# Routing steps on the vector engine batched per wait, and the first half of the one-hot row marking moved to the pool engine

A Trainium2 kernel in raw Bass, reviewed for correctness before it was run.

## The reference

~~~python
import math
import jax
import jax.numpy as jnp
from jax import lax
import numpy as np
D_MODEL = 2048
BATCH = 1
SEQ = 256
DEPTH = 1
GLA_HEADS = 4
GLA_DK = 256
GLA_DV = 512
GLA_GATE_RANK = 16
GLA_GATE_TEMP = 16.0
GLA_CHUNK = 64
DSA_HEADS = 16
DSA_HEAD_DIM = 128
IDX_HEADS = 16
IDX_DIM = 64
DSA_TOPK = 256
DSA_QBLOCK = 128
MEM_LEN = 256
XATTN_HEADS = 4
XATTN_HEAD_DIM = D_MODEL // XATTN_HEADS
PEER_HEADS = 8
PEER_NKEYS = 128
PEER_NEXPERTS = PEER_NKEYS * PEER_NKEYS
PEER_KEY_DIM = 256
PEER_HALF = PEER_KEY_DIM // 2
PEER_TOPK = 16
PEER_BLOCK = 64
ROPE_THETA = 10000.0
RMS_EPS = 1e-6
IN_WIDTHS = (
    GLA_HEADS * GLA_DK,
    GLA_HEADS * GLA_DK,
    GLA_HEADS * GLA_DV,
    GLA_HEADS * GLA_DV,
    GLA_GATE_RANK,
    DSA_HEADS * DSA_HEAD_DIM,
    DSA_HEAD_DIM,
    DSA_HEAD_DIM,
    IDX_HEADS * IDX_DIM,
    IDX_DIM,
    IDX_HEADS,
    D_MODEL,
    D_MODEL,
)
IN_DIM = sum(IN_WIDTHS)
kernel_name = "hybrid_gla_dsa_peer_block"
def rms_norm(x, g):
    xf = x.astype(jnp.float32)
    y = xf * lax.rsqrt(jnp.mean(xf * xf, axis=-1, keepdims=True) + RMS_EPS)
    return (y * g.astype(jnp.float32)).astype(x.dtype)
def rope(x, pos):
    d = x.shape[-1]
    inv = ROPE_THETA ** (-jnp.arange(0, d, 2, dtype=jnp.float32) / d)
    ang = pos.astype(jnp.float32)[..., None] * inv
    cos = jnp.cos(ang)[:, :, None, :]
    sin = jnp.sin(ang)[:, :, None, :]
    xf = x.astype(jnp.float32)
    x1, x2 = xf[..., : d // 2], xf[..., d // 2:]
    out = jnp.concatenate([x1 * cos - x2 * sin, x2 * cos + x1 * sin], axis=-1)
    return out.astype(x.dtype)
def split_cols(p):
    points, acc = [], 0
    for w in IN_WIDTHS[:-1]:
        acc += w
        points.append(acc)
    return jnp.split(p, points, axis=-1)
def gla_chunked(q, k, v, log_a):
    B, S, H, dk = q.shape
    dv = v.shape[-1]
    C = GLA_CHUNK
    nc = S // C
    def to_chunks(t):
        return t.astype(jnp.float32).reshape(B, nc, C, H, -1).transpose(1, 0, 3, 2, 4)
    qc = to_chunks(q * (dk ** -0.5))
    kc, vc, gc = to_chunks(k), to_chunks(v), to_chunks(log_a)
    causal = jnp.tril(jnp.ones((C, C), dtype=bool))[None, None, :, :, None]
    def step(state, inp):
        qb, kb, vb, gb = inp
        b = jnp.cumsum(gb, axis=2)
        o_inter = jnp.einsum('bhcd,bhde->bhce', qb * jnp.exp(b), state)
        diff = jnp.where(causal, b[:, :, :, None, :] - b[:, :, None, :, :], -jnp.inf)
        attn = jnp.einsum('bhijd,bhjd->bhij', qb[:, :, :, None, :] * jnp.exp(diff), kb)
        o_intra = jnp.einsum('bhij,bhje->bhie', attn, vb)
        b_last = b[:, :, -1:, :]
        new_state = jnp.exp(b_last[:, :, 0, :])[..., None] * state + jnp.einsum(
            'bhjd,bhje->bhde', kb * jnp.exp(b_last - b), vb)
        return new_state, o_inter + o_intra
    s0 = jnp.zeros((B, H, dk, dv), jnp.float32)
    _, o = lax.scan(step, s0, (qc, kc, vc, gc))
    return o.transpose(1, 0, 3, 2, 4).reshape(B, S, H, dv).astype(q.dtype)
def dsa_attention(q, k, v, q_idx, k_idx, w_idx):
    B, S, H, dh = q.shape
    topk = min(DSA_TOPK, S // 4)
    QB = DSA_QBLOCK
    nblk = S // QB
    key_pos = jnp.arange(S)
    scale = dh ** -0.5
    def block(i):
        t0 = i * QB
        q_b = lax.dynamic_slice_in_dim(q, t0, QB, axis=1)
        qi_b = lax.dynamic_slice_in_dim(q_idx, t0, QB, axis=1)
        w_b = lax.dynamic_slice_in_dim(w_idx, t0, QB, axis=1)
        t_pos = t0 + jnp.arange(QB)
        s_idx = jnp.einsum('bqhd,bsd->bqhs', qi_b, k_idx).astype(jnp.float32) * (IDX_DIM ** -0.5)
        score = jnp.einsum('bqhs,bqh->bqs', jax.nn.relu(s_idx),
                           w_b.astype(jnp.float32)) * (IDX_HEADS ** -0.5)
        visible = key_pos[None, :] <= t_pos[:, None]
        score = jnp.where(visible[None], score, -jnp.inf)
        _, sel = lax.top_k(score, topk)
        k_sel = jax.vmap(lambda kk, ii: kk[ii])(k, sel)
        v_sel = jax.vmap(lambda vv, ii: vv[ii])(v, sel)
        valid = sel <= t_pos[None, :, None]
        logits = jnp.einsum('bqhd,bqkd->bhqk', q_b, k_sel).astype(jnp.float32) * scale
        logits = jnp.where(valid[:, None], logits, -jnp.inf)
        p = jax.nn.softmax(logits, axis=-1).astype(v.dtype)
        return jnp.einsum('bhqk,bqkd->bqhd', p, v_sel)
    out = lax.map(block, jnp.arange(nblk))
    return out.transpose(1, 0, 2, 3, 4).reshape(B, S, H, dh)
def memory_cross_attention(hn, memn, wq, wk, wv, wo):
    B, S, _ = hn.shape
    M = memn.shape[1]
    q = (hn @ wq).reshape(B, S, XATTN_HEADS, XATTN_HEAD_DIM)
    k = (memn @ wk).reshape(B, M, XATTN_HEADS, XATTN_HEAD_DIM)
    v = (memn @ wv).reshape(B, M, XATTN_HEADS, XATTN_HEAD_DIM)
    logits = jnp.einsum('bshd,bmhd->bhsm', q, k).astype(jnp.float32) * (XATTN_HEAD_DIM ** -0.5)
    p = jax.nn.softmax(logits, axis=-1).astype(v.dtype)
    o = jnp.einsum('bhsm,bmhd->bshd', p, v).reshape(B, S, XATTN_HEADS * XATTN_HEAD_DIM)
    return o @ wo
def peer_ffn(xn, wq, sub_keys, u_tab, v_tab):
    B, S, D = xn.shape
    q = (xn @ wq).reshape(B, S, PEER_HEADS, 2, PEER_HALF)
    s = jnp.einsum('bshpd,hpnd->bshpn', q, sub_keys).astype(jnp.float32)
    top_v, top_i = lax.top_k(s, PEER_TOPK)
    cand = (top_v[..., 0, :, None] + top_v[..., 1, None, :]).reshape(B, S, PEER_HEADS, PEER_TOPK * PEER_TOPK)
    cand_v, cand_i = lax.top_k(cand, PEER_TOPK)
    i1 = jnp.take_along_axis(top_i[..., 0, :], cand_i // PEER_TOPK, axis=-1)
    i2 = jnp.take_along_axis(top_i[..., 1, :], cand_i % PEER_TOPK, axis=-1)
    experts = i1 * PEER_NKEYS + i2
    gates = jax.nn.softmax(cand_v, axis=-1).astype(xn.dtype)
    T = B * S
    nb = T // PEER_BLOCK
    x_b = xn.reshape(nb, PEER_BLOCK, D)
    e_b = experts.reshape(nb, PEER_BLOCK, PEER_HEADS * PEER_TOPK)
    g_b = gates.reshape(nb, PEER_BLOCK, PEER_HEADS * PEER_TOPK)
    def block(args):
        xb, eb, gb = args
        act = jax.nn.gelu(jnp.einsum('td,tkd->tk', xb, u_tab[eb]))
        return jnp.einsum('tk,tkd->td', gb * act, v_tab[eb])
    out = lax.map(block, (x_b, e_b, g_b))
    return out.reshape(B, S, D)
def setup_inputs(seed: int = 0) -> dict:
    key = jax.random.key(seed)
    ks = jax.random.split(key, 24)
    f32 = jnp.float32
    D = D_MODEL
    L = DEPTH
    def nrm(k, shape, scale):
        return jax.random.normal(k, shape, f32) * scale
    def gain(k, shape):
        return 1.0 + 0.02 * jax.random.normal(k, shape, f32)
    return {
        "x": nrm(ks[0], (BATCH, SEQ, D), 1.0),
        "mem": nrm(ks[1], (BATCH, MEM_LEN, D), 1.0),
        "positions": jnp.broadcast_to(jnp.arange(SEQ, dtype=jnp.int32), (BATCH, SEQ)),
        "norm_mix_g": gain(ks[2], (L, D)),
        "w_in": nrm(ks[3], (L, D, IN_DIM), D ** -0.5),
        "gla_gate_w2": nrm(ks[4], (L, GLA_GATE_RANK, GLA_HEADS * GLA_DK), GLA_GATE_RANK ** -0.5),
        "gla_gate_b": nrm(ks[5], (L, GLA_HEADS * GLA_DK), 0.1),
        "gla_head_norm_g": gain(ks[6], (L, GLA_HEADS, GLA_DV)),
        "w_proj_gla": nrm(ks[7], (L, GLA_HEADS * GLA_DV, D), (GLA_HEADS * GLA_DV) ** -0.5),
        "w_proj_dsa": nrm(ks[8], (L, DSA_HEADS * DSA_HEAD_DIM, D), (DSA_HEADS * DSA_HEAD_DIM) ** -0.5),
        "w_out": nrm(ks[9], (L, D, D), D ** -0.5),
        "norm_x_g": gain(ks[10], (L, D)),
        "norm_mem_g": gain(ks[11], (L, D)),
        "w_xq": nrm(ks[12], (L, D, XATTN_HEADS * XATTN_HEAD_DIM), D ** -0.5),
        "w_xk": nrm(ks[13], (L, D, XATTN_HEADS * XATTN_HEAD_DIM), D ** -0.5),
        "w_xv": nrm(ks[14], (L, D, XATTN_HEADS * XATTN_HEAD_DIM), D ** -0.5),
        "w_xo": nrm(ks[15], (L, XATTN_HEADS * XATTN_HEAD_DIM, D), (XATTN_HEADS * XATTN_HEAD_DIM) ** -0.5),
        "norm_ffn_g": gain(ks[16], (L, D)),
        "peer_wq": nrm(ks[17], (L, D, PEER_HEADS * PEER_KEY_DIM), D ** -0.5),
        "peer_sub_keys": nrm(ks[18], (L, PEER_HEADS, 2, PEER_NKEYS, PEER_HALF), PEER_HALF ** -0.5),
        "peer_u": nrm(ks[19], (L, PEER_NEXPERTS, D), D ** -0.5),
        "peer_v": nrm(ks[20], (L, PEER_NEXPERTS, D), 0.5),
        "norm_final_g": gain(ks[21], (D,)),
    }
def reference(x, mem, positions, norm_mix_g, w_in, gla_gate_w2, gla_gate_b, gla_head_norm_g,
              w_proj_gla, w_proj_dsa, w_out, norm_x_g, norm_mem_g, w_xq, w_xk, w_xv, w_xo,
              norm_ffn_g, peer_wq, peer_sub_keys, peer_u, peer_v, norm_final_g):
    B, S, D = x.shape
    h = x
    for l in range(DEPTH):
        a = rms_norm(h, norm_mix_g[l])
        (g_q, g_k, g_v, g_r, g_low, d_q, d_k, d_v, i_q, i_k, i_w, gate_a, gate_b) = split_cols(a @ w_in[l])
        log_a = jax.nn.log_sigmoid((g_low @ gla_gate_w2[l] + gla_gate_b[l]).astype(jnp.float32)) / GLA_GATE_TEMP
        o_a = gla_chunked(g_q.reshape(B, S, GLA_HEADS, GLA_DK),
                          g_k.reshape(B, S, GLA_HEADS, GLA_DK),
                          g_v.reshape(B, S, GLA_HEADS, GLA_DV),
                          log_a.reshape(B, S, GLA_HEADS, GLA_DK))
        o_a = rms_norm(o_a, gla_head_norm_g[l]).reshape(B, S, GLA_HEADS * GLA_DV) * jax.nn.silu(g_r)
        y_a = o_a @ w_proj_gla[l]
        q_b = rope(d_q.reshape(B, S, DSA_HEADS, DSA_HEAD_DIM), positions)
        k_b = rope(d_k[:, :, None, :], positions)[:, :, 0, :]
        qi = rope(i_q.reshape(B, S, IDX_HEADS, IDX_DIM), positions)
        ki = rope(i_k[:, :, None, :], positions)[:, :, 0, :]
        o_b = dsa_attention(q_b, k_b, d_v, qi, ki, i_w).reshape(B, S, DSA_HEADS * DSA_HEAD_DIM)
        y_b = o_b @ w_proj_dsa[l]
        merged = jax.nn.sigmoid(gate_a) * y_a + jax.nn.sigmoid(gate_b) * y_b
        h = h + merged @ w_out[l]
        h = h + memory_cross_attention(rms_norm(h, norm_x_g[l]), rms_norm(mem, norm_mem_g[l]),
                                       w_xq[l], w_xk[l], w_xv[l], w_xo[l])
        h = h + peer_ffn(rms_norm(h, norm_ffn_g[l]), peer_wq[l], peer_sub_keys[l], peer_u[l], peer_v[l])
    return rms_norm(h, norm_final_g)
_drawn_inputs = setup_inputs
def setup_inputs(seed=0):
    import zlib
    import numpy as np
    out = dict(_drawn_inputs(seed))
    spreads = {}
    factors = {'gla_head_norm_g': 2.787,
     'norm_x_g': 4.819,
     'norm_mem_g': 3.886,
     'norm_final_g': 7.622,
     'norm_ffn_g': 5.867}
    for name, (base, spread) in spreads.items():
        noise = np.random.default_rng([zlib.crc32(name.encode()), seed]).standard_normal(out[name].shape)
        drawn = base * np.exp(spread * noise) if base else spread * noise
        out[name] = jnp.asarray(drawn.astype(out[name].dtype))
    for name, factor in factors.items():
        out[name] = (out[name] * factor).astype(out[name].dtype)
    return out
~~~

## The kernel before

This version passed the check below.

Parts that the change does not touch are left out, as marked.

~~~python
from contextlib import ExitStack, contextmanager
import numpy as np
import concourse.bass as bass
from concourse import mybir
F32 = mybir.dt.float32
F32R = mybir.dt.float32r
I32 = mybir.dt.int32
U32 = mybir.dt.uint32
ALU = mybir.AluOpType
ACT = mybir.ActivationFunctionType
AX = mybir.AxisListType
P = 128
T = 256
TT = T // P
D = 2048
KT = D // P
CH = 256
UQ = 4
UK = KT // UQ
EPS = 1e-6
GLA_H, DK, DV, RANK = 4, 256, 512, 16
GATE_TEMP = 16.0
DSA_H, DH, IDX_H, IDX_D = 16, 128, 16, 64
TOPK = min(256, T // 4)
XH, XD = 4, D // 4
PEER_H, NKEYS, PTOP = 8, 128, 16
GROUPS = TT * PEER_H
RING = 8
BATCH = 4
VCOLS = D // 2
PLACES = 8
SPREAD = 16
COL = {}
# ... lines 34 to 39 left out
IN_DIM = _at
IQ = 0
DQ = IQ + 2
GB = DQ + 4
GL = GB + 8
GA = GL + 12
XK = GA + 8
WO = XK + 4
XV = WO + 4
XQ = XV + 4
XO = XQ + 4
PQ = XO + 4
END = PQ + 4
LEVELS = (64, 32, 16, 8, 4, 2, 1)
C_IDENT = 0
C_MASK = P
C_COLS = C_MASK + P * len(LEVELS)
C_IOTA = C_COLS + 8
C_END = C_IOTA + NKEYS
INV_D, SGN_D, INV_I, SGN_I, EPSC = range(C_COLS, C_COLS + 5)
G_MIX, G_X, G_MEM, G_FFN, G_HEAD, G_BIAS, G_ROWS = 0, 16, 32, 48, 64, 80, 88
# ... lines 61 to 63 left out
ROUND = 1.5 * 2.0 ** 23
PI = 3.1415925
HIDDEN = -1.0e38
TAKEN = -3.0e38
NEG = -1.0e30
def constants():
    c = np.zeros((P, C_END), np.float32)
    c[:, C_IDENT:C_IDENT + P] = np.eye(P, dtype=np.float32)
    j, i = np.arange(P)[:, None], np.arange(P)[None, :]
    for n, m in enumerate(LEVELS):
        c[:, C_MASK + n * P:C_MASK + (n + 1) * P] = (j // (2 * m) == i // (2 * m)) & (j % (2 * m) < m) & (i % (2 * m) >= m)
    for d, inv, sgn in ((DH, INV_D, SGN_D), (IDX_D, INV_I, SGN_I)):
        freq = np.float32(10000.0) ** (-np.arange(0, d, 2, dtype=np.float32) / np.float32(d))
        k = np.arange(P) % d
        c[:, inv] = freq[k % (d // 2)]
        c[:, sgn] = np.where(k < d // 2, -1.0, 1.0)
    c[:, EPSC] = EPS
    c[:, C_IOTA:] = np.arange(NKEYS, dtype=np.float32)
    return c
class Chain:
    def __init__(self, eng, sem, apart):
        self.eng, self.sem, self.apart, self.base, self.n = eng, sem, apart, 0, 0
    def __call__(self, ins):
        ins.then_inc(self.sem, 1)
        self.n += 1
        self.apart(self.sem, self.base + self.n)
    @contextmanager
    def loop(self, lo, hi, per):
        start = self.base + self.n
        with self.eng.Fori(lo, hi) as i:
            self.base, self.n = i * per + (start - lo * per), 0
            yield i
            assert self.n == per, f"the body has {self.n} chained steps, not {per}"
        self.base, self.n = start + (hi - lo) * per, 0
class Apart:
    def __init__(self, eng, met):
        self.eng, self.met, self.value = eng, met, eng.alloc_register("wait_value")
    def __call__(self, sem, value):
        if isinstance(value, int):
            wait(self.eng, sem, value)
        else:
            self.eng.reg_mov(self.value, value)
            self.eng.wait_ge(self.met, 1)
            self.eng.wait_ge(sem, self.value)
def wait(eng, sem, value):
    if not isinstance(value, int) or value > 0:
        eng.wait_ge(sem, value)
def hybrid_block(nc, a):
    ctx = ExitStack()
    sems = {}
    def sem(name):
        if name not in sems:
            sems[name] = ctx.enter_context(nc.semaphore(name))
        return sems[name]
    base = (nc.sbuf_base + 63) // 64 * 64
    K = 1024
    def sb(name, shape, at, dt=F32):
        return nc.alloc_sbuf_tensor_at("b_" + name, [P] + list(shape), dt, offset=base + int(at))[:]
    RAW, HI, LO, ACTV, ATTN, HT, SCR, MRG, WRK, SML = (0, 32 * K, 48 * K, 64 * K, 96 * K, 128 * K, 144 * K, 160 * K,
# ... lines 123 to 138 left out
    SMALLW = 3 * P + IDX_H + RANK
# ... lines 140 to 179 left out
    R = MRG + 4 * K
# ... lines 181 to 212 left out
    ti = sb("ti", [2, PTOP], s0 + 128, U32)
    tif = sb("tif", [2, PTOP], s0 + 256)
    cv = sb("cv", [PTOP], s0 + 384)
    ci = sb("ci", [PTOP], s0 + 448, U32)
    cpart = sb("cpart", [2, PTOP], s0 + 512, U32)
    cpartf = sb("cpartf", [2, PTOP], s0 + 640)
    s2 = s1 + 8 * K + 384
    negmax = sb("negmax", [8], s2)
    psums = sb("psums", [8], s2 + 32)
    prec = sb("prec", [8], s2 + 64)
    gsum = sb("gsum", [8], s2 + 96)
    stat = sb("stat", [8], s2 + 128)
    egate = sb("egate", [PTOP], s2 + 160)
    dots = sb("dots", [PTOP], s2 + 224)
    gelu = sb("gelu", [PTOP], s2 + 288)
    stage_place = sb("stage_place", [SPREAD], s2 + 352)
    stage_idx = sb("stage_idx", [4, PTOP], s2 + 416, U32)
    assert base + s2 + 672 <= nc.sbuf_usable_end
    ident = consts[:, C_IDENT:C_IDENT + P]
    def const(n):
        return consts[:, n:n + 1]
    def mask(n):
        return consts[:, C_MASK + n * P:C_MASK + (n + 1) * P]
    bank = [nc.alloc_psum_tensor(f"bank{n}", [P, 512], F32)[:] for n in range(8)]
    proj = [bank[c].rearrange("p (n t) -> p n t", n=2) for c in range(2)]
    w_landed = [sem(f"w_landed{s}") for s in range(2 * UQ)]
    w_high = sem("w_high")
    w_split = sem("w_split")
    units_used = sem("units_used")
    bank_free = [sem(f"bank_free{c}") for c in range(2)]
    def unit(p, c, q=0):
        return 8 * p + 4 * c + q
    def halves(x, m):
        return x.rearrange("p a (n s m) -> p (a n) s m", s=2, m=m)
    def load_pair(sp, apart, p, sources):
        for c, (w, col) in enumerate(sources):
            rows = w.rearrange("(q k p) n -> q p k n", q=UQ, p=P)
            for q in range(UQ):
                apart(w_split, unit(p, c, q) - 2 * UQ + 1)
                sp.dma_start(raw[:, UQ * c + q], rows[q][:, :, bass.ds(col, CH)]).then_inc(w_landed[UQ * c + q], 16)
    def split_high(act, p, c):
        for q in range(UQ):
            act.wait_ge(w_landed[UQ * c + q], p * 16 + 16)
            wait(act, units_used, unit(p, c, q) - UQ + 1)
            act.activation(w_hi[:, q], raw[:, UQ * c + q], ACT.Copy).then_inc(w_high, 1)
    def split_low(dve, p, c):
        for q in range(UQ):
            dve.wait_ge(w_high, unit(p, c, q) + 1)
            dve.tensor_tensor(w_lo[:, q], raw[:, UQ * c + q], w_hi[:, q].bitcast(F32), ALU.subtract).then_inc(w_split, 1)
    def multiply(pe, p, c, hi, lo, tokens_out=False):
        wait(pe, bank_free[c], p)
        for q in range(UQ):
            pe.wait_ge(w_split, unit(p, c, q) + 1)
# ... lines 266 to 276 left out
    def multiplied(eng, p, c):
        eng.wait_ge(units_used, unit(p, c + 1))
    def evacuating(eng, split, p, evac, last=False):
        split(eng, p, 1)
        evac(p, 0)
# ... lines 282 to 286 left out
    NORMS = {"x": (0, 0), "mem": (2, 2), "h2": (6, 2), "h3": (10, 2)}
    OPERANDS = ("x", "mem", "merged", "h2", "h3")
    SUMMED_AHEAD = ("mem", "h2")
    def nth(names, tag, per=1):
        return list(names).index(tag) * per
    def squares(eng, tag, src, quarters, on_activation=True):
        for q in quarters:
            k = slice(4 * q, 4 * q + 4)
            if on_activation:
                eng.activation(scr[:, k], src[:, k], ACT.Square).then_inc(sem("squares_activation"), 1)
            else:
                eng.tensor_tensor(scr[:, k], src[:, k], src[:, k], ALU.mult).then_inc(sem("squares_vector"), 1)
    def squared(eng, tag, q):
        act_before, dve_before = NORMS[tag]
# ... lines 301 to 312 left out
    def sum_tiles(dve, tag):
        for q in range(4):
            squared(dve, tag, q)
        dve.tensor_reduce(rstd, scr.rearrange("p k t -> p t k"), AX.X, ALU.add).then_inc(sem("tile_sums"), 1)
    def norm_sum(pe, tag):
        pe.wait_ge(sem("tile_sums"), nth(SUMMED_AHEAD, tag) + 1)
# ... lines 319 to 344 left out
    TURNED = ("x", "mem")
# ... lines 346 to 366 left out
    FIRST_DQ, LAST_DQ = 2 * DQ, 2 * GB - 1
# ... lines 368 to 376 left out
    def _(sp):
# ... lines 378 to 399 left out
        v_rows = a["peer_v"][0]
        def load_values(b, first=False):
            for n in range(4 * BATCH):
                if not (first and n < 4):
                    apart(sem("v_split"), b * 4 * BATCH + (n - 3))
                rows = v_rows[bass.ds(b * 2 * BATCH * P + n // 2 * P, P)]
                sp.dma_start(v_raw[:, n % 4], rows[:, n % 2 * VCOLS:(n % 2 + 1) * VCOLS]).then_inc(v_landed[n % 4], 16)
        load_values(0, first=True)
        with sp.Fori(1, NKEYS // (2 * BATCH)) as b:
# ... lines 409 to 418 left out
    def _(pool):
        apart = Apart(pool, sem("keep_ready"))
        def drop_hidden(out, in_, fill, done):
            pool.affine_select(out=out[:, 0:P], in_=in_[:, 0:P], compare_op=ALU.is_ge, fill=fill, base=0,
                               pattern=[[-1, P]], channel_multiplier=1)
            pool.affine_select(out=out[:, P:3 * P], in_=in_[:, P:3 * P], compare_op=ALU.is_ge, fill=fill, base=P,
                               pattern=[[-1, T]], channel_multiplier=1).then_inc(done, 1)
        pool.wait_ge(sem("idx_added"), IDX_H)
        drop_hidden(sel_work, score, HIDDEN, sem("hidden_dropped"))
        pool.wait_ge(sem("selected"), 1)
        drop_hidden(keep, score, 0.0, sem("keep_ready"))
        pool.wait_ge(sem("gla_operand"), GLA_H)
        pool.dma_start(memN, a["mem"][0].rearrange("(t p) d -> p t d", p=P)).then_inc(sem("mem_landed"), 16)
        pool.wait_ge(sem("cross_out"), XH)
        pool.dma_start(skN, a["peer_sub_keys"][0].rearrange("h s n d -> n (h s) d")).then_inc(sem("keys_landed"), 16)
        normed(pool, "h3")
        pool.wait_ge(sem("h_rows"), 8)
        for t in range(TT):
            pool.dma_start(xnN[:, t], a["norm_ffn_g"][0].partition_broadcast(P)).then_inc(sem("ffn_gain_landed"), 16)
        u_rows = a["peer_u"][0]
        def gather_rows(g, slot, early=False):
            pool.wait_ge(sem("routed"), g + 1)
            if not early:
                apart(sem("dotted"), g * PTOP + (1 - RING))
            pool.tensor_copy(stage_idx[:, slot], idx_all[:, bass.ds(g * PTOP, PTOP)]).then_inc(sem("idx_staged"), 1)
            apart(sem("idx_staged"), g + 1)
            for k in range(PTOP):
                if early and k == 0:
                    pool.wait_ge(units_used, unit(PQ, 0))
                if early and k == RING // 2:
                    pool.wait_ge(units_used, unit(END, 0))
                if not early or k >= RING:
                    apart(sem("dotted"), g * PTOP + (k - RING + 1))
                pool.indirect_dma_start(u_ring[:, k % RING], None, u_rows,
                                        bass.IndirectOffsetOnAxis(ap=stage_idx[:, slot, k:k + 1], axis=0)
                                        ).then_inc(u_landed[k % RING], 16)
        def mark_places(c, before, count=SPREAD):
            if isinstance(c, int) and c % PEER_H == 0:
                pool.wait_ge(sem("tables_turned"), c // PEER_H + 1)
            apart(sem("places_marked"), before)
            pool.tensor_copy(stage_place, turned[:, 1, bass.ds(c * SPREAD, SPREAD)]).then_inc(sem("place_staged"), 1)
            apart(sem("place_staged"), c + 1)
            for k in range(count):
                if not isinstance(c, int) or c > 0:
                    apart(sem("token_spread"), c * SPREAD + (k + 1 - SPREAD))
                pool.tensor_scalar(col_hot[:, k], consts[:, C_IOTA:], stage_place[:, k:k + 1], None, ALU.is_equal
                                   ).then_inc(sem("places_marked"), 1)
        gather_rows(0, 0, early=True)
        pool.wait_ge(sem("sims_ready"), PEER_H)
        gather_rows(1, 1)
        with pool.Fori(1, 4) as i:
            for s in range(2):
                gather_rows(i * 2 + s, s)
        gather_rows(8, 0)
        mark_places(0, 0)
        with pool.Fori(0, 3) as i:
            for s in range(2):
                gather_rows(i * 2 + (9 + s), 1 - s)
                mark_places(i * 2 + (1 + s), (i * 2 + (1 + s)) * SPREAD)
        gather_rows(15, 1)
        mark_places(7, 7 * SPREAD)
        mark_places(8, 8 * SPREAD, PLACES)
        with pool.Fori(9, GROUPS) as c:
            mark_places(c, c * PLACES + 8 * (SPREAD - PLACES), PLACES)
    @block.scalar
    def _(act):
        act.dma_start(consts, a["consts"]).then_inc(sem("consts_landed"), 16)
        for dst, src in ((gain_rows[G_MIX:G_X], a["norm_mix_g"][0].rearrange("(k p) -> k p", p=P)),
                         (gain_rows[G_X:G_MEM], a["norm_x_g"][0].rearrange("(k p) -> k p", p=P)),
# ... lines 488 to 491 left out
                         (pos_i, a["positions"][0].partition_broadcast(P))):
            act.dma_start(dst, src).then_inc(sem("gains_landed"), 16)
        act.wait_ge(sem("x_landed"), 16)
        for dst, name, w in ((0, "i_k", IDX_D), (IDX_D, "i_k", IDX_D), (P, "d_k", DH), (2 * P, "d_v", DH), (3 * P, "i_w", IDX_H),
# ... lines 496 to 506 left out
        for n, tab in enumerate((sin_d, cos_d, sin_i, cos_i)):
            act.wait_ge(sem("angles"), n + 1)
            act.activation(tab, tab, ACT.Sin).then_inc(sem("tables"), 1)
        def swap_halves(src, w, done):
            for s in range(0, P, w):
                o = s ^ w
# ... lines 513 to 522 left out
        def index_relu(s):
            for h in range(4 * s, 4 * s + 4):
                act.wait_ge(sem("idx_scored"), h + 1)
                wait(act, sem("idx_added"), h - 1)
                act.activation(relu[:, h % 2], bank[2 + h % 4][:, 0:3 * P], ACT.Relu, scale=IDX_D ** -0.5
                               ).then_inc(sem("idx_relued"), 1)
# ... lines 529 to 688 left out
        for h in range(XH):
            def evac(p, c, h=h):
                multiplied(act, p, c)
                wait(act, sem("cross_scored"), h - 1)
                act.activation(qx[:, h % 2, 2 * c:2 * c + 2], proj[c], ACT.Copy).then_inc(bank_free[c], 1)
                if c == 0:
# ... lines 695 to 725 left out
        act.activation(stat[:, 0:2], gsum[:, 0:2], ACT.Sqrt, scale=1.0 / D, bias=const(EPSC)).then_inc(sem("row_root"), 1)
        def peer_pair(p, i, last=False):
            def evac(p, c):
                multiplied(act, p, c)
                wait(act, sem("peer_scored"), i * 2 - 2 + c + 1)
                act.activation(qp[:, c], proj[c], ACT.Copy).then_inc(bank_free[c], 1)
            evacuating(act, split_high, p, evac, last)
# ... lines 733 to 739 left out
        act.wait_ge(sem("keys_ready"), 4)
        def gate_exp(g):
            act.wait_ge(sem("cands_ready"), g + 1)
            act.activation(egate, cv, ACT.Exp, bias=stat[:, 4:5], accum_out=stat[:, 5:6]).then_inc(sem("gate_exped"), 1)
        def spread_out(c):
            for m in range(SPREAD // 4):
                act.wait_ge(sem("token_spread"), c * SPREAD + 4 * m + 4)
                act.activation(spread[:, bass.ds(c * SPREAD + 4 * m, 4)], bank[m % 2].rearrange("p (t i) -> p t i", t=4),
                               ACT.Copy).then_inc(sem("spread_copied"), 1)
        def turned_tables(t):
            act.wait_ge(sem("tables_in_bank"), t + 1)
            act.activation(turned[:, :, t * P:(t + 1) * P], bank[0][:, 0:3 * P].rearrange("p (n t) -> p n t", n=3), ACT.Copy
                           ).then_inc(sem("tables_turned"), 1)
        def expert_gelu(g):
            act.wait_ge(sem("dotted"), g * PTOP + PTOP)
            wait(act, sem("weights_ready"), g)
            act.activation(gelu, dots, ACT.Gelu_apprx_tanh).then_inc(sem("gelu_ready"), 1)
        def split_weights_high(b, slot):
            act.activation(e_hi[:, slot], spread[:, :, bass.ds(b * BATCH, BATCH)].rearrange("p t i -> p i t"), ACT.Copy
                           ).then_inc(sem("e_high"), 1)
        def values_high(b, first=False, last=False):
            for n in range(4 * BATCH):
                act.wait_ge(v_landed[n % 4], b * 64 + (n // 4 + 1) * 16)
# ... lines 763 to 767 left out
                    if not (first and par == 0):
                        act.wait_ge(sem("v_used"), b * 4 * BATCH + par * 2 * BATCH)
                    split_weights_high(b * 2 + (par + 1), 1 - par)
        peer_pair(PQ, 0)
        peer_pair(PQ + 1, 1)
        gate_exp(0)
        peer_pair(PQ + 2, 2)
        gate_exp(1)
        peer_pair(PQ + 3, 3, last=True)
        expert_gelu(0)
        gate_exp(2)
        with act.Fori(1, 8) as g:
            expert_gelu(g)
            gate_exp(g + 2)
        turned_tables(0)
        expert_gelu(8)
        gate_exp(10)
        spread_out(0)
        with act.Fori(9, 14) as g:
            expert_gelu(g)
            gate_exp(g + 2)
            spread_out(g - 8)
        for g in (14, 15):
            expert_gelu(g)
            spread_out(g - 8)
        turned_tables(1)
        with act.Fori(8, GROUPS) as c:
            spread_out(c)
        act.wait_ge(sem("spread_copied"), T // 4)
        split_weights_high(0, 0)
        values_high(0, first=True)
        with act.Fori(1, NKEYS // (2 * BATCH) - 1) as b:
            values_high(b)
        values_high(NKEYS // (2 * BATCH) - 1, last=True)
        for n in (0, 1, 4, 5, 2, 3, 6):
            act.wait_ge(sem("v_used"), 2 * NKEYS - 1 + n % 4 // 2)
            ins = act.activation(hN[:, n // 4, n % 4 * 512:(n % 4 + 1) * 512], bank[n], ACT.Square, accum_out=gsum[:, n:n + 1])
        ins.then_inc(sem("out_squares"), 1)
        act.wait_ge(sem("out_summed"), 1)
        act.activation(stat[:, 6:8], stat[:, 6:8], ACT.Sqrt, scale=1.0 / D, bias=const(EPSC)).then_inc(sem("out_root"), 1)
    @block.tensor
    def _(pe):
# ... lines 810 to 836 left out
        def index_scores(s):
# ... lines 838 to 841 left out
            for h in range(4 * s, 4 * s + 4):
                wait(pe, sem("idx_relued"), h - 3)
                c, n, x = s % 2, h // 2 % 2, slice(IDX_D * (h % 2), IDX_D * (h % 2 + 1))
                b = bank[2 + h % 4]
# ... lines 846 to 862 left out
        def dsa_values(j, par):
            for hh in range(2):
                n, b = 2 * par + hh, bank[6 + hh]
                pe.wait_ge(sem("dsa_probsT"), j * 2 + hh + 1)
                wait(pe, sem("dsa_operand"), j * 2 + hh - 1)
                pe.matmul(b[:, 0:T], vdN[:, 0], probs[:, n, 0:2], start=True, stop=False, skip_group_check=True)
                pe.matmul(b[:, P:T], vdN[:, 1], probs[:, n, 2], start=False, stop=True, skip_group_check=True
# ... lines 870 to 988 left out
        def cross_values(h):
            pe.wait_ge(sem("cross_probsT"), h + 1)
            wait(pe, sem("cross_operand"), h)
            for e in range(4):
                for m in range(2):
# ... lines 994 to 1020 left out
        pe.wait_ge(sem("keys_ready"), 4)
        def turn_rows(steps):
            for j in steps:
                if j >= 4:
# ... lines 1025 to 1033 left out
        def peer_pair(i):
            for c in range(2):
                multiply(pe, i + PQ, c, att_hi, att_lo)
            for c in range(2):
                pe.wait_ge(bank_free[c], i + PQ + 1)
                wait(pe, sem("sims_ready"), i * 2 + c - 1)
                for s in range(2):
                    for t in range(TT):
# ... lines 1042 to 1048 left out
        def turn_tables(t):
            pe.wait_ge(sem("weights_ready"), (t + 1) * PEER_H)
            wait(pe, sem("spread_copied"), t * P // 4)
            for n, src in enumerate((isel_all[:, 0], isel_all[:, 1], w_all)):
                mm = pe.transpose(bank[0][:, n * P:(n + 1) * P], src[:, t * P:(t + 1) * P], ident)
            mm.then_inc(sem("tables_in_bank"), 1)
            pe.wait_ge(sem("tables_turned"), t + 1)
        def spread_weights(c, first=False, shared=False):
            for k in range(SPREAD):
                if k % 4 == 0 and not (first and k < 8):
                    pe.wait_ge(sem("spread_copied"), c * (SPREAD // 4) + (k // 4 - 1))
                if not shared:
                    pe.wait_ge(sem("places_marked"), c * SPREAD + k + 1)
                elif k < PLACES:
                    pe.wait_ge(sem("places_marked"), c * PLACES + (8 * (SPREAD - PLACES) + k + 1))
                elif k % 4 == 0:
                    pe.wait_ge(sem("more_places"), c * ((SPREAD - PLACES) // 4) + ((k - PLACES) // 4 + 1 - 2 * (SPREAD - PLACES)))
                pe.wait_ge(sem("rows_ready"), c * SPREAD + k + 1)
                pe.matmul(bank[k // 4 % 2][:, k % 4 * P:(k % 4 + 1) * P], col_hot[:, k], row_hot[:, k % RING], start=True,
                          stop=True).then_inc(sem("token_spread"), 1)
        def seed(banks):
            for n in banks:
                pe.matmul(bank[n], ident, hN[:, n // 4, n % 4 * 512:(n % 4 + 1) * 512], start=True, stop=False,
                          skip_group_check=True)
        def values(b, last=False):
            for n in range(4 * BATCH):
                if n % (2 * BATCH) == 0:
                    pe.wait_ge(sem("e_split"), b * 2 + (n // (2 * BATCH) + 1))
                pe.wait_ge(sem("v_split"), b * 4 * BATCH + n + 1)
                slot, i, v = n // (2 * BATCH), n // 2 % BATCH, n % 2
                for t in range(TT):
                    for e, x in ((e_hi, v_hi), (e_lo, v_hi), (e_hi, v_lo)):
                        for m in range(2):
# ... lines 1082 to 1084 left out
                mm.then_inc(sem("v_used"), 1)
        pe.wait_ge(sem("sims_ready"), PEER_H)
        seed(range(2, 8))
        turn_tables(0)
# ... lines 1089 to 1100 left out
    def _(dve):
# ... lines 1102 to 1111 left out
        for inv, sin_t, cos_t in ((INV_D, sin_d, cos_d), (INV_I, sin_i, cos_i)):
            link(dve.tensor_scalar(angle, pos_f, const(inv), None, ALU.mult))
            for tab, shift in ((sin_t, 0.0), (cos_t, 0.25)):
# ... lines 1115 to 1120 left out
                link(dve.tensor_scalar(tab, tab, shift * 2 * np.pi, PI, ALU.add, ALU.min))
                dve.tensor_scalar(tab, tab, -PI, None, ALU.max).then_inc(sem("angles"), 1)
        dve.wait_ge(sem("tables"), 4)
        for tab, sgn in ((sin_d, SGN_D), (sin_i, SGN_I)):
            link(dve.tensor_scalar(tab, tab, const(sgn), None, ALU.mult))
        def rope(src, n, cos_t, sin_t, out, done, bank_done=None):
            wide = [P, n, T]
            ins = dve.tensor_tensor(rot[:, 0:n], src, cos_t.unsqueeze(1).broadcast_to(wide), ALU.mult)
            if bank_done is not None:
                ins.then_inc(bank_done, 1)
            link(dve.tensor_tensor(swap[:, 0:n], swap[:, 0:n], sin_t.unsqueeze(1).broadcast_to(wide), ALU.mult))
            dve.tensor_tensor(out, rot[:, 0:n], swap[:, 0:n], ALU.add).then_inc(done, 1)
        dve.wait_ge(sem("small_swapped"), 1)
        rope(bank[2][:, 0:T].unsqueeze(1), 1, cos_i, sin_i, kiT.unsqueeze(1), sem("small_roped"))
        dve.wait_ge(sem("small_swapped"), 2)
        rope(bank[3][:, 0:T].unsqueeze(1), 1, cos_d, sin_d, kdT.unsqueeze(1), sem("small_roped"))
        def index_add(s):
            if s == 0:
                dve.wait_ge(sem("small_copied"), 1)
            for h in range(4 * s, 4 * s + 4):
                dve.wait_ge(sem("idx_relued"), h + 1)
                wait(dve, sem("idx_added"), h)
                for t, (lo, hi) in enumerate(((0, P), (P, 3 * P))):
                    w = idx_w[:, t, h:h + 1]
# ... lines 1145 to 1150 left out
        def select():
            dve.wait_ge(sem("hidden_dropped"), 1)
            for lo, hi in ((0, P), (P, 3 * P)):
                for _ in range(TOPK // 8):
                    link(dve.max(top8, sel_work[:, lo:hi]))
                    link(dve.match_replace(sel_work[:, lo:hi], top8, sel_work[:, lo:hi], TAKEN))
            dve.tensor_scalar(score, sel_work, 2 * HIDDEN, None, ALU.is_le).then_inc(sem("selected"), 1)
        def dsa_softmax(j, par):
            if isinstance(j, int) and j == 0:
# ... lines 1160 to 1304 left out
        def branch_a(i):
            def merge_a(p, c):
                multiplied(dve, p, c)
                link(dve.tensor_tensor(sg[:, c], proj[c], sg[:, c], ALU.mult))
                m = merged[:, bass.ds(i * 4 + 2 * c, 2)]
                dve.tensor_tensor(m, m, sg[:, c], ALU.add).then_inc(bank_free[c], 1)
            evacuating(dve, split_low, i * 2 + GA + 1, merge_a)
        for i in range(3):
# ... lines 1313 to 1319 left out
        operand_low(dve, "merged", merged, att_hi, att_lo)
        def run(first, lo, hi, evac=None):
            def step(i):
                def add_residual(p, c):
                    multiplied(dve, p, c)
                    r = hT[:, bass.ds(i * 4 + 2 * c, 2)]
                    dve.tensor_tensor(r, r, proj[c], ALU.add).then_inc(bank_free[c], 1)
                evacuating(dve, split_low, i + first, evac or add_residual)
            over(dve, lo, hi, step)
# ... lines 1329 to 1336 left out
        def cross_max(h):
            dve.wait_ge(sem("cross_scored"), h + 1)
            m = negmax[:, 2 * (h % 2):2 * (h % 2) + 2]
            link(dve.tensor_reduce(m, bank[2 + h % 2].rearrange("p (t m) -> p t m", t=TT), AX.X, ALU.max))
            dve.tensor_scalar(m, m, -(XD ** -0.5), None, ALU.mult).then_inc(sem("cross_max"), 1)
        def cross_probs(h):
            n = 2 * (h % 2)
# ... lines 1344 to 1364 left out
        cross_low(XH - 2)
        cross_probs(XH - 1)
        cross_low(XH - 1)
        run(XO, 0, 4)
        dve.wait_ge(bank_free[1], PQ)
        squares(dve, "h3", hT, (1, 3), on_activation=False)
        norm_scale(dve, link, "h3", hT, G_FFN)
        operand_low(dve, "h3", scr, att_hi, att_lo)
        dve.wait_ge(sem("row_root"), 1)
        link(dve.reciprocal(stat[:, 2:4], stat[:, 0:2]))
        dve.wait_ge(sem("ffn_gain_landed"), 16 * TT)
        for t in range(TT):
            ins = dve.scalar_tensor_tensor(out=xnN[:, t], in0=hN[:, t], scalar=stat[:, 2 + t:3 + t], in1=xnN[:, t],
                                           op0=ALU.mult, op1=ALU.mult)
        link(ins)
        def top16(values, indices, src, rest):
            link(dve.max(values[:, 0:8], src))
            link(dve.max_index(indices[:, 0:8], values[:, 0:8], src))
            link(dve.match_replace(rest, values[:, 0:8], src, TAKEN))
            link(dve.max(values[:, 8:16], rest))
            link(dve.max_index(indices[:, 8:16], values[:, 8:16], rest))
        wide = [P, PTOP, PTOP]
        def route(g):
            at = bass.ds(g * PTOP, PTOP)
            link(dve.tensor_copy(sc, sims[:, bass.ds(g, 1)].rearrange("p g s n -> p (g s) n")))
            for s in range(2):
                top16(tv[:, s], ti[:, s], sc[:, s], sc2[:, s])
            link(dve.tensor_copy(tif, ti))
            link(dve.tensor_tensor(cand, tv[:, 0].unsqueeze(2).broadcast_to(wide), tv[:, 1].unsqueeze(1).broadcast_to(wide),
                                   ALU.add))
            wait(dve, sem("gate_exped"), g)
            top16(cv, ci, cand.rearrange("p a b -> p (a b)"), cand2.rearrange("p a b -> p (a b)"))
            dve.tensor_scalar(stat[:, 4:5], cv[:, 0:1], -1.0, None, ALU.mult).then_inc(sem("cands_ready"), 1)
            link(dve.tensor_scalar(cpart[:, 0], ci, 4, None, ALU.logical_shift_right))
            link(dve.tensor_scalar(cpart[:, 1], ci, PTOP - 1, None, ALU.bitwise_and))
            link(dve.tensor_copy(cpartf, cpart))
            for s in range(2):
                iota = consts[:, C_IOTA:C_IOTA + PTOP].unsqueeze(1).broadcast_to(wide)
                link(dve.tensor_tensor(onehot, cpartf[:, s].unsqueeze(2).broadcast_to(wide), iota, ALU.is_equal))
                link(dve.tensor_tensor(onehot, onehot, tif[:, s].unsqueeze(1).broadcast_to(wide), ALU.mult))
                link(dve.tensor_reduce(isel_all[:, s, at], onehot, AX.X, ALU.add))
            dve.scalar_tensor_tensor(out=idx_all[:, at], in0=isel_all[:, 0, at], scalar=float(NKEYS), in1=isel_all[:, 1, at],
                                     op0=ALU.mult, op1=ALU.add).then_inc(sem("routed"), 1)
            dve.wait_ge(sem("gate_exped"), g + 1)
            link(dve.reciprocal(stat[:, 5:6], stat[:, 5:6]))
            link(dve.tensor_scalar(gates_all[:, at], egate, stat[:, 5:6], None, ALU.mult))
        def dot_rows(g, t):
            for k in range(PTOP):
                dve.wait_ge(u_landed[k % RING], g * 32 + (k // RING + 1) * 16)
                u = u_ring[:, k % RING]
                dve.tensor_tensor_reduce(u, u, xnN[:, t], 1.0, 0.0, ALU.mult, ALU.add, dots[:, k:k + 1]
                                         ).then_inc(sem("dotted"), 1)
        def weigh(g):
            at = bass.ds(g * PTOP, PTOP)
            dve.wait_ge(sem("gelu_ready"), g + 1)
            dve.tensor_tensor(w_all[:, at], gelu, gates_all[:, at], ALU.mult).then_inc(sem("weights_ready"), 1)
        def mark_rows(c, shared=False):
            if isinstance(c, int) and c % PEER_H == 0:
                dve.wait_ge(sem("tables_turned"), c // PEER_H + 1)
            for k in range(SPREAD):
                if shared and k == PLACES:
                    dve.wait_ge(sem("token_spread"), c * SPREAD)
                    for j in range(PLACES, SPREAD, 4):
                        dve.tensor_tensor(col_hot[:, j:j + 4], consts[:, C_IOTA:].unsqueeze(1).broadcast_to([P, 4, NKEYS]),
                                          turned[:, 1, bass.ds(c * SPREAD + j, 4)].unsqueeze(2).broadcast_to([P, 4, NKEYS]),
                                          ALU.is_equal).then_inc(sem("more_places"), 1)
                if not isinstance(c, int) or c > 0 or k >= RING:
                    dve.wait_ge(sem("token_spread"), c * SPREAD + (k + 1 - RING))
                token = bass.ds(c * SPREAD + k, 1)
                dve.tensor_scalar(row_hot[:, k % RING], consts[:, C_IOTA:], turned[:, 0, token], turned[:, 2, token],
                                  ALU.is_equal, ALU.mult).then_inc(sem("rows_ready"), 1)
        def split_weights_low(b, slot):
            dve.wait_ge(sem("e_high"), b + 1)
            dve.tensor_tensor(e_lo[:, slot], spread[:, :, bass.ds(b * BATCH, BATCH)].rearrange("p t i -> p i t"),
                              e_hi[:, slot].bitcast(F32), ALU.subtract).then_inc(sem("e_split"), 1)
        def values_low(b, last=False):
            for n in range(4 * BATCH):
                dve.wait_ge(sem("v_high"), b * 4 * BATCH + n + 1)
                dve.tensor_tensor(v_lo[:, n % 2], v_raw[:, n % 4], v_hi[:, n % 2].bitcast(F32), ALU.subtract
                                  ).then_inc(sem("v_split"), 1)
                if n % (2 * BATCH) == 3 and not (last and n > 4):
                    par = n // (2 * BATCH)
# ... lines 1447 to 1450 left out
        run(PQ, 2, 3, nothing)
        dve.wait_ge(sem("sims_ready"), 2)
        route(1)
        evacuating(dve, split_low, PQ + 3, nothing, last=True)
        dve.wait_ge(sem("sims_ready"), PEER_H)
        dot_rows(0, 0)
        route(2)
        weigh(0)
        with link.loop(1, 8, ROUTE_PER) as g:
            dot_rows(g, 0)
            route(g + 2)
            weigh(g)
        dot_rows(8, 1)
        route(10)
        weigh(8)
        mark_rows(0)
        with link.loop(9, 14, ROUTE_PER) as g:
            dot_rows(g, 1)
            route(g + 2)
            weigh(g)
            mark_rows(g - 8)
        for g in (14, 15):
            dot_rows(g, 1)
            weigh(g)
            mark_rows(g - 8)
        mark_rows(8, shared=True)
        with dve.Fori(9, GROUPS) as c:
            mark_rows(c, shared=True)
        split_weights_low(0, 0)
        with dve.Fori(0, NKEYS // (2 * BATCH) - 1) as b:
            values_low(b)
        values_low(NKEYS // (2 * BATCH) - 1, last=True)
        dve.wait_ge(sem("v_used"), 2 * NKEYS)
        link(dve.tensor_copy(hN[:, 1, 3 * 512:], bank[7]))
        link(dve.tensor_tensor_reduce(hN[:, 1, 3 * 512:], hN[:, 1, 3 * 512:], hN[:, 1, 3 * 512:], 1.0, 0.0, ALU.mult, ALU.add,
                                      gsum[:, 7:8]))
        dve.wait_ge(sem("out_squares"), 1)
        dve.tensor_reduce(stat[:, 6:8], gsum.rearrange("p (t n) -> p t n", t=TT), AX.X, ALU.add).then_inc(sem("out_summed"), 1)
        dve.wait_ge(sem("out_root"), 1)
        link(dve.reciprocal(stat[:, 0:2], stat[:, 6:8]))
        dve.wait_ge(sem("final_gain_landed"), 16)
        for t in range(TT):
            for n in range(4):
# ... lines 1494 to 1497 left out
DSA_PER = 14
GLA_PER = 8
ROUTE_PER = 29
_INS = ['x', 'mem', 'positions', 'norm_mix_g', 'w_in', 'gla_gate_w2', 'gla_gate_b', 'gla_head_norm_g', 'w_proj_gla',
        'w_proj_dsa', 'w_out', 'norm_x_g', 'norm_mem_g', 'w_xq', 'w_xk', 'w_xv', 'w_xo', 'norm_ffn_g', 'peer_wq',
        'peer_sub_keys', 'peer_u', 'peer_v', 'norm_final_g']
def kernel(**inputs):
# ... lines 1505 to 1509 left out
    args = {n[3:]: nc.dram_tensor(n, v.shape, mybir.dt.from_np(v.dtype), kind="ExternalInput").ap() for n, v in arrays.items()}
    args["out"] = nc.dram_tensor("out_0", (1, T, D), F32, kind="ExternalOutput").ap()
# ... lines 1512 to 1515 left out
~~~

## The change

The change shortens the vector engine's critical path through expert routing and weight spreading. `Chain` now takes several independent steps and waits once for all of them, so the two key halves in `route` run side by side, with `cand2` serving as a second one-hot buffer. For the first 128 tokens the pool engine builds both the place and the row one-hots from a three-row staging tile and counts the rows in `rows_marked`. The vector engine's `mark_rows` then serves only chunks 8 to 15, and the activation engine drains each spread chunk before its gelu and gate work.

~~~diff
--- before.py
+++ after.py
@@ -82,11 +82,12 @@
     return c
 class Chain:
     def __init__(self, eng, sem, apart):
         self.eng, self.sem, self.apart, self.base, self.n = eng, sem, apart, 0, 0
-    def __call__(self, ins):
-        ins.then_inc(self.sem, 1)
-        self.n += 1
+    def __call__(self, *steps):
+        for ins in steps:
+            ins.then_inc(self.sem, 1)
+            self.n += 1
         self.apart(self.sem, self.base + self.n)
     @contextmanager
     def loop(self, lo, hi, per):
         start = self.base + self.n
@@ -224,11 +225,11 @@
     stat = sb("stat", [8], s2 + 128)
     egate = sb("egate", [PTOP], s2 + 160)
     dots = sb("dots", [PTOP], s2 + 224)
     gelu = sb("gelu", [PTOP], s2 + 288)
-    stage_place = sb("stage_place", [SPREAD], s2 + 352)
+    stage_place = sb("stage_place", [3, SPREAD], s2 + 672)
     stage_idx = sb("stage_idx", [4, PTOP], s2 + 416, U32)
-    assert base + s2 + 672 <= nc.sbuf_usable_end
+    assert base + s2 + 864 <= nc.sbuf_usable_end
     ident = consts[:, C_IDENT:C_IDENT + P]
     def const(n):
         return consts[:, n:n + 1]
     def mask(n):
@@ -455,15 +456,21 @@
         def mark_places(c, before, count=SPREAD):
             if isinstance(c, int) and c % PEER_H == 0:
                 pool.wait_ge(sem("tables_turned"), c // PEER_H + 1)
             apart(sem("places_marked"), before)
-            pool.tensor_copy(stage_place, turned[:, 1, bass.ds(c * SPREAD, SPREAD)]).then_inc(sem("place_staged"), 1)
+            apart(sem("rows_marked"), before if count == SPREAD else 8 * SPREAD)
+            pool.tensor_copy(stage_place, turned[:, :, bass.ds(c * SPREAD, SPREAD)]).then_inc(sem("place_staged"), 1)
             apart(sem("place_staged"), c + 1)
             for k in range(count):
                 if not isinstance(c, int) or c > 0:
                     apart(sem("token_spread"), c * SPREAD + (k + 1 - SPREAD))
-                pool.tensor_scalar(col_hot[:, k], consts[:, C_IOTA:], stage_place[:, k:k + 1], None, ALU.is_equal
+                pool.tensor_scalar(col_hot[:, k], consts[:, C_IOTA:], stage_place[:, 1, k:k + 1], None, ALU.is_equal
                                    ).then_inc(sem("places_marked"), 1)
+                if count == SPREAD:
+                    if not isinstance(c, int) or c > 0 or k >= RING:
+                        apart(sem("token_spread"), c * SPREAD + (k + 1 - RING))
+                    pool.tensor_scalar(row_hot[:, k % RING], consts[:, C_IOTA:], stage_place[:, 0, k:k + 1],
+                                       stage_place[:, 2, k:k + 1], ALU.is_equal, ALU.mult).then_inc(sem("rows_marked"), 1)
         gather_rows(0, 0, early=True)
         pool.wait_ge(sem("sims_ready"), PEER_H)
         gather_rows(1, 1)
         with pool.Fori(1, 4) as i:
@@ -779,18 +786,15 @@
         with act.Fori(1, 8) as g:
             expert_gelu(g)
             gate_exp(g + 2)
         turned_tables(0)
-        expert_gelu(8)
-        gate_exp(10)
-        spread_out(0)
-        with act.Fori(9, 14) as g:
+        with act.Fori(8, 14) as g:
+            spread_out(g - 8)
             expert_gelu(g)
             gate_exp(g + 2)
+        for g in (14, 15):
             spread_out(g - 8)
-        for g in (14, 15):
             expert_gelu(g)
-            spread_out(g - 8)
         turned_tables(1)
         with act.Fori(8, GROUPS) as c:
             spread_out(c)
         act.wait_ge(sem("spread_copied"), T // 4)
@@ -1062,9 +1066,12 @@
                 elif k < PLACES:
                     pe.wait_ge(sem("places_marked"), c * PLACES + (8 * (SPREAD - PLACES) + k + 1))
                 elif k % 4 == 0:
                     pe.wait_ge(sem("more_places"), c * ((SPREAD - PLACES) // 4) + ((k - PLACES) // 4 + 1 - 2 * (SPREAD - PLACES)))
-                pe.wait_ge(sem("rows_ready"), c * SPREAD + k + 1)
+                if shared:
+                    pe.wait_ge(sem("rows_ready"), c * SPREAD + (k + 1 - P))
+                else:
+                    pe.wait_ge(sem("rows_marked"), c * SPREAD + k + 1)
                 pe.matmul(bank[k // 4 % 2][:, k % 4 * P:(k % 4 + 1) * P], col_hot[:, k], row_hot[:, k % RING], start=True,
                           stop=True).then_inc(sem("token_spread"), 1)
         def seed(banks):
             for n in banks:
@@ -1376,34 +1383,34 @@
         for t in range(TT):
             ins = dve.scalar_tensor_tensor(out=xnN[:, t], in0=hN[:, t], scalar=stat[:, 2 + t:3 + t], in1=xnN[:, t],
                                            op0=ALU.mult, op1=ALU.mult)
         link(ins)
-        def top16(values, indices, src, rest):
-            link(dve.max(values[:, 0:8], src))
-            link(dve.max_index(indices[:, 0:8], values[:, 0:8], src))
-            link(dve.match_replace(rest, values[:, 0:8], src, TAKEN))
-            link(dve.max(values[:, 8:16], rest))
-            link(dve.max_index(indices[:, 8:16], values[:, 8:16], rest))
+        def top16(*rows):
+            link(*[dve.max(v[:, 0:8], src) for v, i, src, rest in rows])
+            link(*[dve.max_index(i[:, 0:8], v[:, 0:8], src) for v, i, src, rest in rows],
+                 *[dve.match_replace(rest, v[:, 0:8], src, TAKEN) for v, i, src, rest in rows])
+            link(*[dve.max(v[:, 8:16], rest) for v, i, src, rest in rows])
+            link(*[dve.max_index(i[:, 8:16], v[:, 8:16], rest) for v, i, src, rest in rows])
         wide = [P, PTOP, PTOP]
+        iota = consts[:, C_IOTA:C_IOTA + PTOP].unsqueeze(1).broadcast_to(wide)
         def route(g):
             at = bass.ds(g * PTOP, PTOP)
             link(dve.tensor_copy(sc, sims[:, bass.ds(g, 1)].rearrange("p g s n -> p (g s) n")))
-            for s in range(2):
-                top16(tv[:, s], ti[:, s], sc[:, s], sc2[:, s])
-            link(dve.tensor_copy(tif, ti))
-            link(dve.tensor_tensor(cand, tv[:, 0].unsqueeze(2).broadcast_to(wide), tv[:, 1].unsqueeze(1).broadcast_to(wide),
+            top16(*[(tv[:, s], ti[:, s], sc[:, s], sc2[:, s]) for s in range(2)])
+            wait(dve, sem("gate_exped"), g)
+            link(dve.tensor_copy(tif, ti),
+                 dve.tensor_tensor(cand, tv[:, 0].unsqueeze(2).broadcast_to(wide), tv[:, 1].unsqueeze(1).broadcast_to(wide),
                                    ALU.add))
-            wait(dve, sem("gate_exped"), g)
-            top16(cv, ci, cand.rearrange("p a b -> p (a b)"), cand2.rearrange("p a b -> p (a b)"))
+            top16((cv, ci, cand.rearrange("p a b -> p (a b)"), cand2.rearrange("p a b -> p (a b)")))
             dve.tensor_scalar(stat[:, 4:5], cv[:, 0:1], -1.0, None, ALU.mult).then_inc(sem("cands_ready"), 1)
-            link(dve.tensor_scalar(cpart[:, 0], ci, 4, None, ALU.logical_shift_right))
-            link(dve.tensor_scalar(cpart[:, 1], ci, PTOP - 1, None, ALU.bitwise_and))
+            link(dve.tensor_scalar(cpart[:, 0], ci, 4, None, ALU.logical_shift_right),
+                 dve.tensor_scalar(cpart[:, 1], ci, PTOP - 1, None, ALU.bitwise_and))
             link(dve.tensor_copy(cpartf, cpart))
-            for s in range(2):
-                iota = consts[:, C_IOTA:C_IOTA + PTOP].unsqueeze(1).broadcast_to(wide)
-                link(dve.tensor_tensor(onehot, cpartf[:, s].unsqueeze(2).broadcast_to(wide), iota, ALU.is_equal))
-                link(dve.tensor_tensor(onehot, onehot, tif[:, s].unsqueeze(1).broadcast_to(wide), ALU.mult))
-                link(dve.tensor_reduce(isel_all[:, s, at], onehot, AX.X, ALU.add))
+            hot = (onehot, cand2)
+            link(*[dve.tensor_tensor(hot[s], cpartf[:, s].unsqueeze(2).broadcast_to(wide), iota, ALU.is_equal)
+                   for s in range(2)])
+            link(*[dve.tensor_tensor(hot[s], hot[s], tif[:, s].unsqueeze(1).broadcast_to(wide), ALU.mult) for s in range(2)])
+            link(*[dve.tensor_reduce(isel_all[:, s, at], hot[s], AX.X, ALU.add) for s in range(2)])
             dve.scalar_tensor_tensor(out=idx_all[:, at], in0=isel_all[:, 0, at], scalar=float(NKEYS), in1=isel_all[:, 1, at],
                                      op0=ALU.mult, op1=ALU.add).then_inc(sem("routed"), 1)
             dve.wait_ge(sem("gate_exped"), g + 1)
             link(dve.reciprocal(stat[:, 5:6], stat[:, 5:6]))
@@ -1417,19 +1424,19 @@
         def weigh(g):
             at = bass.ds(g * PTOP, PTOP)
             dve.wait_ge(sem("gelu_ready"), g + 1)
             dve.tensor_tensor(w_all[:, at], gelu, gates_all[:, at], ALU.mult).then_inc(sem("weights_ready"), 1)
-        def mark_rows(c, shared=False):
-            if isinstance(c, int) and c % PEER_H == 0:
-                dve.wait_ge(sem("tables_turned"), c // PEER_H + 1)
+        def mark_rows(c):
+            if isinstance(c, int):
+                dve.wait_ge(sem("tables_turned"), TT)
             for k in range(SPREAD):
-                if shared and k == PLACES:
+                if k == PLACES:
                     dve.wait_ge(sem("token_spread"), c * SPREAD)
                     for j in range(PLACES, SPREAD, 4):
                         dve.tensor_tensor(col_hot[:, j:j + 4], consts[:, C_IOTA:].unsqueeze(1).broadcast_to([P, 4, NKEYS]),
                                           turned[:, 1, bass.ds(c * SPREAD + j, 4)].unsqueeze(2).broadcast_to([P, 4, NKEYS]),
                                           ALU.is_equal).then_inc(sem("more_places"), 1)
-                if not isinstance(c, int) or c > 0 or k >= RING:
+                if k != PLACES:
                     dve.wait_ge(sem("token_spread"), c * SPREAD + (k + 1 - RING))
                 token = bass.ds(c * SPREAD + k, 1)
                 dve.tensor_scalar(row_hot[:, k % RING], consts[:, C_IOTA:], turned[:, 0, token], turned[:, 2, token],
                                   ALU.is_equal, ALU.mult).then_inc(sem("rows_ready"), 1)
@@ -1462,21 +1469,18 @@
             weigh(g)
         dot_rows(8, 1)
         route(10)
         weigh(8)
-        mark_rows(0)
         with link.loop(9, 14, ROUTE_PER) as g:
             dot_rows(g, 1)
             route(g + 2)
             weigh(g)
-            mark_rows(g - 8)
         for g in (14, 15):
             dot_rows(g, 1)
             weigh(g)
-            mark_rows(g - 8)
-        mark_rows(8, shared=True)
+        mark_rows(8)
         with dve.Fori(9, GROUPS) as c:
-            mark_rows(c, shared=True)
+            mark_rows(c)
         split_weights_low(0, 0)
         with dve.Fori(0, NKEYS // (2 * BATCH) - 1) as b:
             values_low(b)
         values_low(NKEYS // (2 * BATCH) - 1, last=True)
~~~

## The check

The check is the build for the chip, then a run in the instruction-level simulator with its race detector on. The run must end, and the outputs must be finite and agree with the reference within bounds. The ways it can end:

A. it passes
B. a data race: two accesses to the same memory (SBUF, PSUM or DRAM) that nothing orders, a PSUM bank conflict among them
C. a semaphore race: a wait that different increments can meet, or an increment or clear that is not ordered with a wait and can change what the wait sees
D. deadlock or hang: instructions wait on each other for ever, whether the build finds the cycle, the simulator stops, or the run times out
E. NaN or inf turns up in an output or on the way
F. wrong values: finite, but they differ from the reference by more than the check allows
G. a read of memory that was never written or still holds another tile's data, or an access out of bounds
H. the build refuses the kernel: no space, an operand or instruction that the hardware rules do not allow, or a check of the builder such as low-precision accumulation
I. the chip stops the program with an error

## The review, before the run

**Chain counts.** `route` has 1 + 10 + 2 + 5 + 2 + 1 + 2 + 2 + 2 + 2 = 29 linked steps, which equals `ROUTE_PER`. Each batch is waited on at its final count, and only the vector engine increments that semaphore.

**Independence inside a batch.** `max_index` and `match_replace` both read `v` and `src` and write `i` and `rest`, which are distinct. `tif` and `cand` have different sources and outputs. `cand2` is last read by the linked `max_index`, so its reuse as `hot[1]` is ordered, provided it does not alias `onehot` in the lines left out. Moving the `gate_exped` wait earlier is harmless, because the previous `route` already waited for that value.

**stage_place.** 3 × 16 × 4 = 192 bytes from `s2 + 672` ends at `s2 + 864`, as asserted. The remaining SBUF space is not visible. Reuse is ordered by `places_marked` and `rows_marked`, both at `c * SPREAD` for c up to 8. For later chunks `rows_marked` stays at 128, which is correct.

**Pool row marking.** `row_hot[:, k % RING]` for token c·16+k waits for `token_spread` ≥ c·16+k−7. That is exactly the count at which the slot's earlier token has been consumed. The tensor engine waits `rows_marked` ≥ c·16+k+1 for these chunks. For shared chunks it waits `rows_ready` ≥ c·16+k+1−128, which matches a counter that now starts at chunk 8.

**Deadlock.**
- Pool's `mark_places(0)` follows `gather_rows(8, 0)`, which needs `dotted` ≥ 136. The vector engine supplies that in `dot_rows(8, 1)`, before `route(10)`.
- `route(10)` stalls until `gate_exp(10)`, which follows `spread_out(0)`. That needs only the pool and tensor engines.
- For chunk 1, pool needs `dotted` 152 from `dot_rows(9, 1)`, which runs after `weigh(8)` and so after `expert_gelu(8)`. The activation engine has already passed that point.
- The pattern repeats through `spread_out(7)`, `expert_gelu(15)` and `turned_tables(1)`. No cycle appears.

**Handover at chunk 8.** `tables_turned` ≥ `TT` implies `spread_copied` ≥ 32, hence `token_spread` ≥ 128. All pool-written rows have been consumed by then.

**Least trusted place: `mark_rows`.** The old code made the slot-reuse wait for every k in chunks 8 and up. The new code reads `if k != PLACES:` before `dve.wait_ge(sem("token_spread"), c * SPREAD + (k + 1 - RING))`.

At k = 8 the skipped wait would ask for c·16+1. The wait that remains in the `k == PLACES` branch is `dve.wait_ge(sem("token_spread"), c * SPREAD)`, which is one lower. That value covers `col_hot[8:16]`, last used by the previous chunk. It does not cover `row_hot[:, 0]`, which token k = 0 of the same chunk uses.

For c = 8, the vector engine writes `row_hot[:, 0]` for token 128 and raises `rows_ready`. It then writes slots 1 to 7; the wait at k = 7 is `token_spread` ≥ 128. At k = 8 it waits for 128 again, issues the two `more_places` operations, and overwrites `row_hot[:, 0]` for token 136. The tensor engine's matmul for token 128, which raises `token_spread` to 129, reads that slot with nothing ordering it before the overwrite.

No other wait closes this. `more_places` is only an outgoing signal, and the next wait, for c·16+2 at k = 9, comes after the write. The two wide operations make the matmul likely to have finished in time, so values may be right by luck. The pair is still unordered in all eight shared chunks, and a race detector that follows semaphores should report it at chunk 8.

Chances: A 6%, B 84%, C 2%, D 2%, E 0.5%, F 2.5%, G 0.5%, H 2%, I 0.5%.

Forecast: B.

## The result

The version failed with a data race.

~~~text
RaceCondition: Single-core race (core 0)
WRITE(b_row_hot_116) without proper synchronization with prior op WRITE(b_row_hot_116) which is DVE instruction #2134, but this WRITE is only synchronized with DVE instructions through #2133.
Prior Instruction I-17473 : DVE TensorScalarPtr wait:S[token_spread]>=121 out=[dt.float32@b_row_hot_116_set:[[1024, 128], [1, 128]]] in=[dt.float32@b_consts_124_set+1032:[[1160, 128], [1, 128]], dt.float32@b_turned_135_set+128:[[768, 128], [1, 1]], dt.float32@b_turned_135_set+640:[[768, 128], [1, 1]]] op0=AluOpType.is_equal reverse0=False op1=AluOpType.mult reverse1=False apply_transpose=False is_tensor_scalar_addr=False is_scalar_tensor_tensor=False is_tensor_tensor_scan=False negate_second_output=False  update:S[rows_ready]++1
Current Instruction I-17491 : DVE TensorScalarPtr out=[dt.float32@b_row_hot_116_set:[[1024, 128], [1, 128]]] in=[dt.float32@b_consts_124_set+1032:[[1160, 128], [1, 128]], dt.float32@b_turned_135_set+136:[[768, 128], [1, 1]], dt.float32@b_turned_135_set+648:[[768, 128], [1, 1]]] op0=AluOpType.is_equal reverse0=False op1=AluOpType.mult reverse1=False apply_transpose=False is_tensor_scalar_addr=False is_scalar_tensor_tensor=False is_tensor_tensor_scan=False negate_second_output=False  update:S[rows_ready]++1
~~~

## The repair

A later version passed the same check. Against the failing version:

~~~diff
--- before.py
+++ after.py
@@ -1429,20 +1429,19 @@
             if isinstance(c, int):
                 dve.wait_ge(sem("tables_turned"), TT)
             for k in range(SPREAD):
                 if k == PLACES:
                     dve.wait_ge(sem("token_spread"), c * SPREAD)
                     for j in range(PLACES, SPREAD, 4):
                         dve.tensor_tensor(col_hot[:, j:j + 4], consts[:, C_IOTA:].unsqueeze(1).broadcast_to([P, 4, NKEYS]),
                                           turned[:, 1, bass.ds(c * SPREAD + j, 4)].unsqueeze(2).broadcast_to([P, 4, NKEYS]),
                                           ALU.is_equal).then_inc(sem("more_places"), 1)
-                if k != PLACES:
-                    dve.wait_ge(sem("token_spread"), c * SPREAD + (k + 1 - RING))
+                dve.wait_ge(sem("token_spread"), c * SPREAD + (k + 1 - RING))
                 token = bass.ds(c * SPREAD + k, 1)
                 dve.tensor_scalar(row_hot[:, k % RING], consts[:, C_IOTA:], turned[:, 0, token], turned[:, 2, token],
                                   ALU.is_equal, ALU.mult).then_inc(sem("rows_ready"), 1)
         def split_weights_low(b, slot):
             dve.wait_ge(sem("e_high"), b + 1)
             dve.tensor_tensor(e_lo[:, slot], spread[:, :, bass.ds(b * BATCH, BATCH)].rearrange("p t i -> p i t"),
                               e_hi[:, slot].bitcast(F32), ALU.subtract).then_inc(sem("e_split"), 1)
         def values_low(b, last=False):
             for n in range(4 * BATCH):
~~~

## Why

The fault is one dropped wait in `mark_rows`. `row_hot` has `RING` = 8 slots and a chunk has 16 tokens, so token k = 8 of a chunk reuses the slot of token k = 0. Reuse needs proof that the matmul of token k = 0 has finished, which is `token_spread` ≥ c·16 + 1.

The old line `if not isinstance(c, int) or c > 0 or k >= RING:` was true for every token of chunks 8 and up, so that wait was always issued. The change replaced it with `if k != PLACES:`, which skips exactly k = 8.

The wait left at that step is `dve.wait_ge(sem("token_spread"), c * SPREAD)`, for chunk 8 a wait for 128. The wait at k = 7 already asks for 8·16 + 7 + 1 − 8 = 128, so k = 8 learns nothing new. The extra wait covers `col_hot[:, 8:16]`, last read by the previous chunk. It does not cover `row_hot[:, 0]`, last read by this chunk.

The message fits token by token:

- The prior instruction reads `b_turned_135_set+128` and `+640`. A row of `turned` holds 256 elements, so these are rows 0 and 2 at token 128, that is c = 8, k = 0. Its `wait:S[token_spread]>=121` equals 128 + 1 − 8.
- The current instruction reads `+136` and `+648`, token 136, k = 8. It prints no wait. Both write the same address of `b_row_hot_116`.

The tool names the pair of writes, not the matmul's read. Program order on the vector engine did not satisfy it. A signal that follows token 128's write would do, and `token_spread` reaching 128 is no such signal. The matmul for token 127 takes its row from the pool engine through `rows_marked`, so it carries nothing about a vector write in chunk 8. The matmul for token 128 does: it waits for `rows_ready` ≥ 128 + 1 − 128 = 1, the increment made by that very write. Its own increment takes `token_spread` to 129, the value that was no longer awaited.

The same gap leaves the overwrite unordered against the matmul that reads slot 0 for token 128. By the code, both pairs recur in every chunk from 8 to 15.

The repair deletes `if k != PLACES:` and makes the wait unconditional. At c = 8, k = 8 it asks for 129. That orders the matmul before the second write; the matmul's own wait on `rows_ready` already orders the first write before it. It cures the fault, since it restores the true buffer release and does not merely quiet the report.

It adds no cycle. Matmul 128 needs `rows_ready` ≥ 1, `places_marked` ≥ 129 and `spread_copied` ≥ 31, none of which depends on token 136. The repair holds no other edit. The repaired version passed, so the `Chain` batches, the `stage_place` layout, the pool's row marking and the reordered activation steps are not the cause.

The evidence does not show whether the values would have come out wrong, because the run stopped at the race. Instruction #2133 is not printed. It may be the last `weigh`, which reaches the vector engine through `weights_ready` and `tables_turned`, but that is an inference.

## On a chip

It could do harm: if the tensor engine lags, the matmul for the first token of a chunk from 8 to 15 could read the row one-hot of its ninth and put a wrong expert weight in place, and nothing in the code would report it. This rests on the code and on the Trainium skill's "Trainium Architecture — The Big Picture", which says engines run in parallel and order their accesses only through semaphores. How often the tensor engine would be that late is shown by nothing here, and the write pair alone, on one engine, is not shown to do harm.

## The review in hindsight

The review was right. The step that decided it was comparing the guard `if k != PLACES:` with the condition it replaced, then computing the skipped wait: "At k = 8 the skipped wait would ask for c·16+1", against the remaining one, "which is one lower". It also noted that the wait at k = 7 already asks for 128, and it named slot 0 and tokens 128 and 136, the slot and the tokens in the message.

One small gap: it described only the tensor engine's read against the overwrite. The tool reported the two vector writes to the same slot. Both hang on the missing value 129, because the matmul that gives it waits for the first write's `rows_ready`. The review did not say that these two writes on one engine also need that signal in this check.

## What to carry to other kernels

When a change drops a wait because a neighbouring wait on the same semaphore seems to cover it, compute both thresholds. Here they differed by one, and the two waits guarded different buffers. In a ring smaller than the chunk, work out the release value for the first reuse within the chunk separately from the release of the previous chunk. Two writes to one slot by the vector engine also need a wait on a completion signal, or an explicit drain, between them for the race detector: program order alone was not accepted.
